# A change to a kernel

A Trainium2 kernel in Tile for eight cores. Each change is traced through the code before it is run; then its result is given, and at the end why.

## The reference

~~~python
import jax, jax.numpy as jnp
from jax import lax
import numpy as np
D_MODEL = 1024
BATCH = 1
SEQ = 1024
DEPTH = 1
GRID_W = 64
N_ATT_HEADS = 8
ATT_HEAD_DIM = 64
D_ATT = N_ATT_HEADS * ATT_HEAD_DIM
WIN_H_MAX = 8
WIN_W = 16
Q_BLOCK_W = 16
KV_BLOCK_W = Q_BLOCK_W + WIN_W
N_COL_BLOCKS = GRID_W // Q_BLOCK_W
D_REC = D_MODEL
N_REC_BLOCKS = 16
REC_BLOCK = D_REC // N_REC_BLOCKS
CONV_W = 4
LRU_C = 8.0
N_DIR = 2
D_FF = 4 * D_MODEL
EPS = 1e-6
D_IN = 3 * D_ATT + 2 * D_REC + 2 * D_MODEL
SPLITS = [int(v) for v in np.cumsum([D_ATT, D_ATT, D_ATT, D_REC, D_REC, D_MODEL])]
kernel_name = "hybrid_natten_rglru_gated_encoder"
def rms_norm(x, g):
    x32 = x.astype(jnp.float32)
    y = x32 * lax.rsqrt(jnp.mean(x32 * x32, axis=-1, keepdims=True) + EPS)
    return (y * g.astype(jnp.float32)).astype(x.dtype)
def neighbourhood_attention(q, k, v, rpb):
    b, s, h, dh = q.shape
    rows = s // GRID_W
    kh = min(WIN_H_MAX, rows)
    r = np.arange(rows)
    row_start = np.clip(r - kh // 2, 0, rows - kh)
    row_idx = row_start[:, None] + np.arange(kh)[None, :]
    n = np.arange(N_COL_BLOCKS)
    col_start = np.clip(n * Q_BLOCK_W - WIN_W // 2, 0, GRID_W - KV_BLOCK_W)
    col_idx = col_start[:, None] + np.arange(KV_BLOCK_W)[None, :]
    qc = n[:, None] * Q_BLOCK_W + np.arange(Q_BLOCK_W)[None, :]
    win_start = np.clip(qc - WIN_W // 2, 0, GRID_W - WIN_W)
    kc = col_idx[:, None, :]
    valid = (kc >= win_start[..., None]) & (kc < win_start[..., None] + WIN_W)
    d_row = row_idx - r[:, None] + (WIN_H_MAX - 1)
    d_col = np.clip(kc - qc[..., None], -(WIN_W - 1), WIN_W - 1) + (WIN_W - 1)
    scale = ATT_HEAD_DIM ** -0.5
    q_blk = (q * scale).reshape(b, rows, N_COL_BLOCKS, Q_BLOCK_W, h, dh).transpose(0, 4, 1, 2, 3, 5)
    k_grid = k.reshape(b, rows, GRID_W, h, dh).transpose(0, 3, 1, 2, 4)
    v_grid = v.reshape(b, rows, GRID_W, h, dh).transpose(0, 3, 1, 2, 4)
    ri = row_idx[:, None, :, None]
    ci = col_idx[None, :, None, :]
    kg = k_grid[:, :, ri, ci]
    vg = v_grid[:, :, ri, ci]
    scores = jnp.einsum('bhrnqd,bhrnikd->bhrnqik', q_blk, kg).astype(jnp.float32)
    bias = rpb.astype(jnp.float32)[:, d_row[:, None, None, :, None], d_col[None, :, :, None, :]]
    scores = scores + bias[None]
    scores = jnp.where(valid[:, :, None, :], scores, -1e30)
    probs = jax.nn.softmax(scores, axis=(-2, -1)).astype(v.dtype)
    out = jnp.einsum('bhrnqik,bhrnikd->bhrnqd', probs, vg)
    return out.transpose(0, 2, 3, 4, 1, 5).reshape(b, s, h * dh)
def centred_depthwise_conv(u, w, bias):
    s = u.shape[1]
    left = CONV_W // 2
    right = CONV_W - 1 - left
    up = jnp.pad(u, ((0, 0), (left, right), (0, 0)))
    out = bias
    for j in range(CONV_W):
        out = out + up[:, j:j + s] * w[j]
    return out
def block_diag_linear(u, w, b):
    bsz, s, c = u.shape
    ub = u.reshape(bsz, s, N_REC_BLOCKS, REC_BLOCK)
    return jnp.einsum('bsnc,ncd->bsnd', ub, w).reshape(bsz, s, c) + b
def rg_lru(u, w_a, b_a, w_i, b_i, lam, reverse):
    r_gate = jax.nn.sigmoid(block_diag_linear(u, w_a, b_a)).astype(jnp.float32)
    i_gate = jax.nn.sigmoid(block_diag_linear(u, w_i, b_i))
    log_a = -LRU_C * r_gate * jax.nn.softplus(-lam.astype(jnp.float32))
    a = jnp.exp(log_a)
    mult = jnp.sqrt(jnp.maximum(-jnp.expm1(2.0 * log_a), 0.0))
    bx = mult * (i_gate * u).astype(jnp.float32)
    def combine(c1, c2):
        a1, b1 = c1
        a2, b2 = c2
        return a1 * a2, a2 * b1 + b2
    _, h = lax.associative_scan(combine, (a, bx), axis=1, reverse=reverse)
    return h.astype(u.dtype)
def setup_float32(seed: int = 0) -> dict:
    key = jax.random.key(0)
    ks = jax.random.split(key, 20)
    f32 = jnp.float32
    nrm = lambda k, shape, fan_in: jax.random.normal(k, shape, f32) * (fan_in ** -0.5)
    x = jax.random.normal(ks[0], (BATCH, SEQ, D_MODEL), f32)
    ln1_g = 1.0 + 0.05 * jax.random.normal(ks[1], (DEPTH, D_MODEL), f32)
    w_in = nrm(ks[2], (DEPTH, D_MODEL, D_IN), D_MODEL)
    b_in = 0.02 * jax.random.normal(ks[3], (DEPTH, D_IN), f32)
    rpb = 0.02 * jax.random.normal(ks[4], (DEPTH, N_ATT_HEADS, 2 * WIN_H_MAX - 1, 2 * WIN_W - 1), f32)
    w_att_o = nrm(ks[5], (DEPTH, D_ATT, D_MODEL), D_ATT)
    conv_w = nrm(ks[6], (DEPTH, CONV_W, D_REC), CONV_W)
    conv_b = 0.02 * jax.random.normal(ks[7], (DEPTH, D_REC), f32)
    w_rg_a = nrm(ks[8], (DEPTH, N_DIR, N_REC_BLOCKS, REC_BLOCK, REC_BLOCK), REC_BLOCK)
    b_rg_a = 0.02 * jax.random.normal(ks[9], (DEPTH, N_DIR, D_REC), f32)
    w_rg_i = nrm(ks[10], (DEPTH, N_DIR, N_REC_BLOCKS, REC_BLOCK, REC_BLOCK), REC_BLOCK)
    b_rg_i = 0.02 * jax.random.normal(ks[11], (DEPTH, N_DIR, D_REC), f32)
    a_c = jax.random.uniform(ks[12], (DEPTH, N_DIR, D_REC), f32, 0.9, 0.999)
    a0 = a_c ** (1.0 / LRU_C)
    lru_lambda = jnp.log(a0) - jnp.log1p(-a0)
    w_rec_o = nrm(ks[13], (DEPTH, D_REC, D_MODEL), D_REC)
    w_out = nrm(ks[14], (DEPTH, D_MODEL, D_MODEL), D_MODEL)
    ln2_g = 1.0 + 0.05 * jax.random.normal(ks[15], (DEPTH, D_MODEL), f32)
    w_ff1 = nrm(ks[16], (DEPTH, D_MODEL, D_FF), D_MODEL)
    w_ff2 = nrm(ks[17], (DEPTH, D_FF, D_MODEL), D_FF)
    lnf_g = 1.0 + 0.05 * jax.random.normal(ks[18], (D_MODEL,), f32)
    return {"x": x, "ln1_g": ln1_g, "w_in": w_in, "b_in": b_in, "rpb": rpb,
            "w_att_o": w_att_o, "conv_w": conv_w, "conv_b": conv_b,
            "w_rg_a": w_rg_a, "b_rg_a": b_rg_a, "w_rg_i": w_rg_i, "b_rg_i": b_rg_i,
            "lru_lambda": lru_lambda, "w_rec_o": w_rec_o, "w_out": w_out,
            "ln2_g": ln2_g, "w_ff1": w_ff1, "w_ff2": w_ff2, "lnf_g": lnf_g}
def reference_float32(x, ln1_g, w_in, b_in, rpb, w_att_o, conv_w, conv_b, w_rg_a, b_rg_a,
              w_rg_i, b_rg_i, lru_lambda, w_rec_o, w_out, ln2_g, w_ff1, w_ff2, lnf_g):
    b, s, _ = x.shape
    for l in range(DEPTH):
        h = rms_norm(x, ln1_g[l])
        z = h @ w_in[l] + b_in[l]
        q, k, v, u, y_branch, g_att, g_rec = jnp.split(z, SPLITS, axis=-1)
        q = q.reshape(b, s, N_ATT_HEADS, ATT_HEAD_DIM)
        k = k.reshape(b, s, N_ATT_HEADS, ATT_HEAD_DIM)
        v = v.reshape(b, s, N_ATT_HEADS, ATT_HEAD_DIM)
        y_att = neighbourhood_attention(q, k, v, rpb[l]) @ w_att_o[l]
        u = centred_depthwise_conv(u, conv_w[l], conv_b[l])
        h_fwd = rg_lru(u, w_rg_a[l, 0], b_rg_a[l, 0], w_rg_i[l, 0], b_rg_i[l, 0], lru_lambda[l, 0], False)
        h_bwd = rg_lru(u, w_rg_a[l, 1], b_rg_a[l, 1], w_rg_i[l, 1], b_rg_i[l, 1], lru_lambda[l, 1], True)
        y_rec = ((h_fwd + h_bwd) * jax.nn.gelu(y_branch)) @ w_rec_o[l]
        mixed = jax.nn.sigmoid(g_att) * y_att + jax.nn.sigmoid(g_rec) * y_rec
        x = x + mixed @ w_out[l]
        h2 = rms_norm(x, ln2_g[l])
        x = x + jnp.square(jax.nn.relu(h2 @ w_ff1[l])) @ w_ff2[l]
    return rms_norm(x, lnf_g)
_drawn_inputs = setup_float32
def setup_float32(seed=0):
    import zlib
    import numpy as np
    out = dict(_drawn_inputs(seed))
    spreads = {}
    factors = {'rpb': 37.053, 'b_rg_a': 34.065, 'b_rg_i': 25.203}
    for name, (base, spread) in spreads.items():
        noise = np.random.default_rng([zlib.crc32(name.encode()), seed]).standard_normal(out[name].shape)
        drawn = base * np.exp(spread * noise) if base else spread * noise
        out[name] = __import__('jax').numpy.asarray(drawn.astype(out[name].dtype))
    for name, factor in factors.items():
        out[name] = (out[name] * factor).astype(out[name].dtype)
    return out
def setup_inputs():
    return {k: jnp.asarray(v).astype(jnp.bfloat16) for k, v in setup_float32(0).items()}
def reference(**inputs):
    out = reference_float32(**{k: v.astype(jnp.float32) for k, v in inputs.items()})
    return jax.tree.map(lambda v: v.astype(jnp.bfloat16), out)
~~~

## The kernel

This version passes the check below. Lines that stand in the diff are not repeated here, as marked.

~~~python
import concourse.bass as bass
from concourse import mybir
from concourse.masks import make_identity
BF = mybir.dt.bfloat16
F32 = mybir.dt.float32
AF = mybir.ActivationFunctionType
OP = mybir.AluOpType
AX = mybir.AxisListType
C8 = ("core_a", "core_b", "hbm")
EPS = 1e-6
NEG = -1e30
def input_shard_spec():
    return {
        "x": (None, C8, None),
        "rpb": (None, C8, None, None),
        "conv_w": (None, None, C8),
        "conv_b": (None, C8),
        "w_rg_a": (None, None, C8, None, None),
        "b_rg_a": (None, None, C8),
        "w_rg_i": (None, None, C8, None, None),
        "b_rg_i": (None, None, C8),
        "lru_lambda": (None, None, C8),
    }
def kernel(tc, ins, outs):
    nc = tc.nc
    G = [list(range(8))]
    V, S, T, P = nc.vector, nc.scalar, nc.tensor, nc.gpsimd
    import contextlib
    es = contextlib.ExitStack()
    with es:
        es.enter_context(tc.manual_schedule())
# ... lines 32 to 43 stand in the diff
                              reason="weight load pacing")
        attR = keep.tile([64, 8, 128], BF, name="attR")
        recR = keep.tile([128, 8, 128], BF, name="recR")
        gaR = keep.tile([128, 8, 128], BF, name="gaR")
        grR = keep.tile([128, 8, 128], BF, name="grR")
        xs = keep.tile([128, 1024], BF, name="xs")
        ident = keep.tile([128, 128], BF, name="ident")
        ident2 = keep.tile([128, 128], BF, name="ident2")
        cols = keep.tile([128, 48], F32, name="cols")
        halfc = keep.tile([128, 48], F32, name="halfc")
        ssq = keep.tile([128, 8], F32, name="ssq")
        epst = keep.tile([128, 1], F32, name="epst")
        quart = keep.tile([128, 1], F32, name="quart")
        bq8 = keep.tile([128, 1], F32, name="bq8")
        sp = keep.tile([128, 4, 2], F32, name="sp")
        n4 = keep.tile([128, 2], F32, name="n4")
        sm = keep.tile([128, 8, 4], F32, name="sm")
        fin = keep.tile([128, 8], F32, name="fin")
        rows1 = p1.tile([8, 128], BF, name="rows1")
        rows = p1.tile([48, 128], BF, name="rows")
        diagr = p1.tile([128, 128], BF, name="diagr")
        junk = p1.tile([128, 1024], BF, name="junk")
        zero = p1.tile([128, 512], BF, name="zero")
        hown = p1.tile([128, 8, 128], BF, name="hown")
        diag = p1.tile([128, 4, 128], BF, name="diag")
        wg = p1.tile([128, 4, 128], BF, name="wg")
        sel = p1.tile([128, 4, 2, 128], BF, name="sel")
        wqk = p1.tile([128, 8, 2, 64], BF, name="wqk")
        wv = p1.tile([128, 8, 64], BF, name="wv")
        vnat = p1.tile([128, 8, 64], BF, name="vnat")
        upad = p1.tile([128, 1028], BF, name="upad")
        bias_ = [p1.tile([128, 1552], BF, name=f"bias{h}") for h in range(2)]
        bias = [b[:, 0:1536].rearrange("p (n k) -> p n k", n=4) for b in bias_]
        qT = p1.tile([64, 1024], BF, name="qT")
        kT = p1.tile([64, 1024], BF, name="kT")
        vsb = p1.tile([128, 4, 4, 64], BF, name="vsb")
        prs = [p1.tile([128, 384], BF, name=f"pr{i}") for i in range(4)]
        pTs = [p1.tile([128, 3, 128], BF, name=f"pT{i}") for i in range(4)]
        attT = p1.tile([64, 1024], BF, name="attT")
        ta = [p1.tile([128, 1024], F32, name=f"ta{d}") for d in range(2)]
        ti = [p1.tile([128, 1024], BF, name=f"ti{d}") for d in range(2)]
        a2 = [p1.tile([128, 1024], F32, name=f"a2{d}") for d in range(2)]
        wu = p1.tile([128, 1024], F32, name="wu")
        uc = p1.tile([128, 1024], BF, name="uc")
        gy = p1.tile([128, 1024], BF, name="gy")
        rec = p1.tile([128, 1024], BF, name="rec")
        wi = [p1.tile([128, 8, 128], BF, name=f"wi{s}") for s in range(4)]
        hT = [p1.tile([128, 8, 256], BF, name=f"hT{j}") for j in range(4)]
        gt = [junk, p1.tile([128, 1024], BF, name="gt1")]
        watt = wm.tile([128, 4, 1024], BF, name="watt", offset=0)
        wrec = wm.tile([128, 8, 1024], BF, name="wrec", offset=8192)
        wout = wm.tile([128, 8, 1024], BF, name="wout", offset=24576)
        w1 = [wp.tile([128, 8, 512], BF, name=f"w1_{m}") for m in range(8)]
        tb = dram.tile([4, 16, 15, 32], BF, name="tb")
        neg = rec[0:64, 0:480]
        V.memset(neg, NEG)
        V.memset(epst[:], EPS)
        V.memset(rows[:], 0.0)
        V.memset(zero[:], 0.0)
# ... lines 103 to 158 stand in the diff
            return bass.AP(tensor=tap.tensor, offset=tap.offset + off, ap=dims)
        def rpap(off, dims):
            return bass.AP(tensor=rp.tensor, offset=rp.offset + off, ap=dims)
        CS, NS = 480, 7680
        for n in (1, 2):
            nc.sync.dma_start(out=tbap(n * NS, [[CS + 1, 16], [32, 15], [1, 16]]),
                              in_=rpap(7, [[0, 16], [31, 15], [1, 16]]))
        nc.sync.dma_start(out=tbap(0, [[32, 15], [CS, 8], [1, 16]]),
                          in_=rpap(15, [[31, 15], [-1, 8], [1, 16]]))
        nc.sync.dma_start(out=tbap(8 * CS, [[CS + 1, 8], [32, 15], [1, 16]]),
                          in_=rpap(7, [[0, 8], [31, 15], [1, 16]]))
        nc.sync.dma_start(out=tbap(3 * NS + 8, [[CS + 1, 8], [32, 15], [1, 16]]),
# ... lines 171 to 176 stand in the diff
                nc.gpsimd.dma_start(
                    out=wg[b * 64:(b + 1) * 64, 2 * gi:2 * gi + 2, b * 64:(b + 1) * 64],
                    in_=ins[nm][0][:, b].rearrange("d c e -> c d e"),
                )
        for h in range(2):
            V.memset(bias_[h][:], NEG)
            for rl in range(8):
# ... lines 184 to 190 stand in the diff
        pst = psum.tile([128, 48], BF, tag="bank", name="pst")
        T.transpose(pst[:], rows[:], ident[0:48, 0:48])
        V.tensor_copy(cols[:, 0:16], pst[:, 0:16])
        V.tensor_copy(cols[:, 24:48], pst[:, 24:48])
        V.tensor_scalar(halfc[:, 0:16], cols[:, 0:16], 0.5, None, OP.mult)
        V.tensor_scalar(bq8[:], cols[:, 0:1], 0.125, None, OP.mult)
        lam = cols[:, 14:16]
        V.tensor_scalar(sp[:, 0], lam, -1.0, 0.0, OP.mult, OP.max)
        V.scalar_tensor_tensor(sp[:, 1], lam, -1.0, lam, OP.mult, OP.min)
        for j in range(4):
            V.tensor_scalar(diag[:, j, :], ident[:], cols[:, 5 + j:6 + j], None, OP.mult)
        S.activation(sp[:, 1], sp[:, 1], AF.Exp)
        S.activation(sp[:, 2], sp[:, 1], AF.Ln, bias=1.0)
        V.tensor_tensor(sp[:, 3], sp[:, 0], sp[:, 2], OP.add)
# ... lines 205 to 211 stand in the diff
            for par in range(2):
                P.tensor_copy(sel[:, n, par, par * 64:(par + 1) * 64].rearrange("p (r c) -> p r c", r=2),
                              ident[:].rearrange("p (r c) -> p r c", r=2)[:, :, c0:c0 + 32])
        P.tensor_scalar(ident2[:], ident[:], 2.0, None, OP.mult)
        for j in range(4):
            cc.wait_inc(cc.sems[j], inc, acquire=[hT[j][:]])
        def zmm(ps, w, j, n, kk):
            return T.matmul(ps[:].rearrange("p (a b) -> p a b", a=4), w,
                            hT[j][:, 4 * n:4 * n + 4, kk * 128:(kk + 1) * 128],
                            start=(j == 0 and kk == 0), stop=(j == 3 and kk == 1))
        Ms = [lambda k: wi[0][:, k, :], lambda k: wqk[:, k].rearrange("p s c -> p (s c)")]
        zps = [[bank(f"z{m}{n}") for n in range(2)] for m in range(2)]
        for j in range(4):
            for m in range(2):
                for n in range(2):
                    for kk in range(2):
                        zmm(zps[m][n], Ms[m](2 * j + kk), j, n, kk)
# ... lines 229 to 236 stand in the diff
            return d
        ld(wv[:], w_qkv[:, :, 2, bass.ds(pid * 64, 64)], gathered)
        for s in range(1, 4):
# ... lines 240 to 251 stand in the diff
            sl = slice(n * 512, (n + 1) * 512)
            S.activation(qT[:, sl].rearrange("p (m r c) -> p r m c", m=4, r=8)[:, ::-1],
                         zps[1][n][0:64, :].rearrange("p (r m c) -> p r m c", r=8, m=4), AF.Identity, bias=bq8[0:64], scale=0.125)
            S.activation(kT[:, sl], zps[1][n][64:128, :], AF.Identity, bias=cols[64:128, 0:1])
        for n in range(2):
            cb = bank(f"cv{n}")
            for j in range(4):
                T.matmul(cb[:], diag[:, j, :], upad[:, n * 512 + j:n * 512 + j + 512], start=(j == 0), stop=(j == 3))
            V.tensor_scalar(uc[:, n * 512:(n + 1) * 512], cb[:], cols[:, 9:10], None, OP.add)
        vb = bank("vb")
        def vproj(r0):
            for R in range(r0, r0 + 4):
                for k in range(8):
                    j, kk = divmod(k, 2)
                    T.matmul(vb[:, R * 64:(R + 1) * 64], hT[j][:, R, kk * 128:(kk + 1) * 128], wv[:, k, :],
                             start=(k == 0), stop=(k == 7))
        cstart = [0, 8, 24, 32]
# ... lines 269 to 287 stand in the diff
                T.transpose(pt_[:, t, :], pr[:, t * 128:(t + 1) * 128], ident[:])
            V.tensor_copy(pTs[i % 4][:], pt_[:])
        def pv(i):
            h, n = divmod(i, 4)
            if n == 0:
                avs[h] = bank(f"av{h}")
            for t in range(3):
                T.matmul(avs[h][0:64, n * 128:(n + 1) * 128], vsb[:, h + t, n, :], pTs[i % 4][:, t, :],
                         start=(t == 0), stop=(t == 2))
        def attout(h):
            V.tensor_scalar(
                attT[:, h * 512:(h + 1) * 512].rearrange("p (r n c) -> p n r c", r=8, n=4)[:, :, ::-1],
                avs[h][0:64, :].rearrange("p (n r c) -> p n r c", n=4, r=8), cols[0:64, 32:33], None, OP.add)
        def gates(d):
            for dst, gi in ((ta[d], 0), (ti[d], 1)):
                for n in range(2):
                    sl = slice(n * 512, (n + 1) * 512)
# ... lines 305 to 333 stand in the diff
                n = 2 * n2 + nn
                for par in range(2):
                    T.matmul(vk[:, nn * 256:(nn + 1) * 256].rearrange("p (g d) -> p g d", g=4), sel[:, n, par, :],
                             vnat[:].rearrange("p (g t) d -> p g t d", t=2)[:, :, par, :],
# ... lines 338 to 393 stand in the diff
        w2 = [p2.tile([128, 4, 1024], BF, name=f"w2_{g}") for g in range(8)]
        lnf = p2.tile([128, 1024], BF, name="lnf")
        attK = p2.tile([128, 4, 128], BF, name="attK")
        mix = p2.tile([128, 8, 128], BF, name="mix")
        t1 = [p2.tile([128, 256], F32, name=f"t1{g}") for g in range(4)]
        t2 = [p2.tile([128, 256], F32, name=f"t2{g}") for g in range(2)]
        x2 = p2.tile([128, 1024], F32, name="x2")
        x2b = p2.tile([128, 1024], BF, name="x2b")
        x2T = p2.tile([128, 8, 128], BF, name="x2T")
        junk2 = p2.tile([128, 512], BF, name="junk2")
        act = wm.tile([128, 32, 128], BF, name="act", offset=0)
# ... lines 405 to 424 stand in the diff
        for g in range(4):
            yr = bank(f"yr{g}")
            for m in (2 * g, 2 * g + 1):
# ... lines 428 to 435 stand in the diff
                for k in ks:
                    T.matmul(po[n][:], mix[:, k, :], wout[:, k, n * 512:(n + 1) * 512], start=False, stop=(k == 7))
# ... lines 438 to 444 stand in the diff
                            cols[:, 24 + 2 * q:26 + 2 * q].unsqueeze(2).broadcast_to([128, 2, 128]), OP.mult)
        for n in range(2):
            sl = slice(n * 512, (n + 1) * 512)
            V.tensor_scalar(x2[:, sl], po[n][:], 0.5, None, OP.mult)
            S.activation(junk2[:], x2[:, sl], AF.Square, accum_out=ssq[:, 3 + n:4 + n])
        V.tensor_tensor(ssq[:, 3:4], ssq[:, 3:4], ssq[:, 4:5], OP.add)
        V.tensor_scalar(ssq[:, 3:4], ssq[:, 3:4], 1.0 / 1024, EPS, OP.mult, OP.add)
        V.reciprocal(ssq[:, 5:6], ssq[:, 3:4])
        for mg in range(8):
            fb = bank(f"f{mg}")
            for mi in range(4):
                for k in range(8):
                    T.matmul(fb[:, mi * 128:(mi + 1) * 128], w1[mg][:, k, mi * 128:(mi + 1) * 128], x2T[:, k, :],
                             start=(k == 0), stop=(k == 7))
            rl_ = rls[mg % 2]
            S.activation(rl_[:], fb[:], AF.Relu)
            V.tensor_tensor(act[:, 4 * mg:4 * mg + 4].rearrange("p a b -> p (a b)"), rl_[:], rl_[:], OP.mult)
        S.activation(fin[:, 3:4], epst[:], AF.Sqrt)
        y = wm.tile([128, 1024], F32, name="y", offset=8192)
        yl = wm.tile([128, 1024], F32, name="yl", offset=12288)
        ob = wm.tile([128, 1024], BF, name="ob", offset=16384)
        allo = wm.tile([128, 8, 1024], BF, name="allo", offset=18432)
        pf = [bank(f"pf{n}") for n in range(2)]
        def ff2(n, k):
            T.matmul(pf[n][:], act[:, k, :], w2[k // 4][:, k % 4, n * 512:(n + 1) * 512], start=(k == 0), stop=(k == 31))
        for k in range(24):
            for n in range(2):
                ff2(n, k)
        for n in range(2):
            sl = slice(n * 512, (n + 1) * 512)
            for k in range(24, 32):
                ff2(n, k)
            V.scalar_tensor_tensor(y[:, sl], pf[n][:], ssq[:, 5:6], x2[:, sl], OP.mult, OP.add)
            S.activation(junk2[:], y[:, sl], AF.Square, accum_out=ssq[:, 6 + n:7 + n])
            (P if n == 0 else V).tensor_tensor(yl[:, sl], y[:, sl], lnf[:, sl], OP.mult)
        V.tensor_tensor(fin[:, 0:1], ssq[:, 6:7], ssq[:, 7:8], OP.add)
        S.activation(fin[:, 1:2], fin[:, 0:1], AF.Sqrt, scale=1.0 / 1024, bias=epst[:])
        V.reciprocal(fin[:, 2:3], fin[:, 1:2])
        S.activation(ob[:, 0:512], yl[:, 0:512], AF.Copy, scale=fin[:, 2:3])
        V.tensor_scalar(ob[:, 512:1024], yl[:, 512:1024], fin[:, 2:3], None, OP.mult)
        with tc.collective(replica_groups=G, shared_outs=[allo[:]], sems=1) as c2:
            inc = c2.remote_dma_broadcast_einops(allo[:], ob[:], remote_sem=c2.sems[0], repeat="R p f -> S p R f")
            c2.wait_inc(c2.sems[0], inc, acquire=[allo[:]])
        nc.sync.dma_start(out=outs[0][0].rearrange("(k p) c -> p k c", p=128), in_=allo[:])
~~~

## The check

Each version is built for the chip and then run in the instruction-level simulator with its race detector on. The run must end, and the outputs must be finite and agree with the reference within bounds. A version can fail by a data race, a semaphore race, a deadlock, NaN or inf, wrong values, a read of memory that it has not written, or a refusal by the build. The simulator fills memory that was never written with NaN and refuses most reads of bytes that still belong to an earlier tile. Tile gives a tile its slot at its first write; tiles of one tag take their slots in the order in which the code first writes them, while other ready work may be reordered; a deadlock over slots is found when the kernel is built.

## Change 1, to the kernel above

~~~diff
--- before.py
+++ after.py
@@ -32,12 +32,14 @@
         wp = es.enter_context(tc.sbuf_pool(name="wp", bufs=1))
         wm = es.enter_context(tc.sbuf_pool(name="wm", bufs=1))
         keep = es.enter_context(tc.sbuf_pool(name="keep", bufs=1))
-        psum = es.enter_context(tc.psum_pool(name="psum", bufs=8))
+        psum = es.enter_context(tc.psum_pool(name="psum", bufs=5))
         dram = es.enter_context(tc.tile_pool(name="dram", bufs=1, space=bass.MemoryType.DRAM))
         ph1 = tc.sbuf_pool(name="ph1", bufs=1)
         p1 = ph1.__enter__()
         def bank(name):
             return psum.tile([128, 512], F32, tag="bank", name=name)
+        def scbank(name):
+            return psum.tile([128, 512], F32, tag="sc", bufs=3, name=name)
         def after(inst, other):
             tc.add_manual_dep(inst.ins, other.ins.name,
                               mybir.DependencyInfo(mybir.DependencyClass.Sync, mybir.DependencyReason.DATA),
@@ -103,56 +105,29 @@
         V.memset(quart[:], 0.25)
         V.memset(upad[:, 0:2], 0.0)
         V.memset(upad[:, 1026:1028], 0.0)
+        nc.scalar.dma_start(out=xs[:], in_=ins["x"][0])
+        pid = nc.sync.partition_id()
         make_identity(nc, ident[:])
         S.activation(fin[:, 0:1], epst[:], AF.Sqrt)
-        nc.sync.dma_start(out=xs[:], in_=ins["x"][0])
-        nc.sync.dma_start(out=rows1[:], in_=ins["ln1_g"][0].rearrange("(a c) -> a c", c=128))
-        nc.sync.dma_start(out=rows[14:16, :], in_=ins["lru_lambda"][0])
-        nc.sync.dma_start(out=rows[12:14, :], in_=ins["b_rg_i"][0])
-        nc.sync.dma_start(out=tb[:].rearrange("n c d k -> (n c) (d k)"), in_=neg)
-        pid = nc.sync.partition_id()
         w_in = ins["w_in"][0].rearrange("(k p) c -> p k c", p=128)
         w_big = w_in[:, :, 1536:5632].rearrange("p k (s c) -> p k s c", s=4)
         w_qkv = w_in[:, :, 0:1536].rearrange("p k (s c) -> p k s c", s=3)
         b_in = ins["b_in"]
         bqkv = b_in[:, 0:1536].rearrange("o (s c) -> o s c", s=3)
         nc.sync.dma_start(out=wi[0][:], in_=w_big[:, :, 0, bass.ds(pid * 128, 128)])
+        nc.gpsimd.dma_start(out=tb[:].rearrange("n c d k -> (n c) (d k)"), in_=neg)
+        nc.gpsimd.dma_start(out=rows1[:], in_=ins["ln1_g"][0].rearrange("(a c) -> a c", c=128))
         for s in range(2):
             nc.sync.dma_start(out=wqk[:, :, s, :], in_=w_qkv[:, :, s, bass.ds(pid * 64, 64)])
-        nc.sync.dma_start(out=rows[1:5, :], in_=b_in[0, 1536:5632].rearrange("(s c) -> s c", s=4)[:, bass.ds(pid * 128, 128)])
-        nc.sync.dma_start(out=rows[0:1, :].rearrange("o (s c) -> o s c", s=2), in_=bqkv[:, 0:2, bass.ds(pid * 64, 64)])
-        nc.sync.dma_start(out=rows[32:33, 0:64], in_=bqkv[:, 2, bass.ds(pid * 64, 64)])
+        nc.gpsimd.dma_start(out=rows[14:16, :], in_=ins["lru_lambda"][0])
         nc.gpsimd.dma_start(out=rows[24:32, :], in_=ins["ln2_g"][0].rearrange("(a c) -> a c", c=128))
         nc.gpsimd.dma_start(out=rows[5:9, :], in_=ins["conv_w"][0])
         nc.gpsimd.dma_start(out=rows[9:10, :], in_=ins["conv_b"][:])
         nc.gpsimd.dma_start(out=rows[10:12, :], in_=ins["b_rg_a"][0])
-        wb = bank("warm")
-        for _ in range(9):
-            T.matmul(wb[:], zero[:, 0:128], zero[:], start=True, stop=True)
-        S.activation(junk[:, 0:512], xs[:, 0:512], AF.Square, accum_out=ssq[:, 0:1])
-        V.scalar_tensor_tensor(hown[:, 4:8, :].rearrange("p a b -> p (a b)"), xs[:, 512:1024], 1.0, xs[:, 512:1024],
-                               OP.mult, OP.mult, accum_out=ssq[:, 7:8])
-        V.tensor_tensor(ssq[:, 0:1], ssq[:, 0:1], ssq[:, 7:8], OP.add)
-        S.activation(ssq[:, 1:2], ssq[:, 0:1], AF.Sqrt, scale=1.0 / 1024, bias=epst[:])
-        pst1 = psum.tile([128, 8], BF, tag="bank", name="pst1")
-        T.transpose(pst1[:], rows1[:], ident[0:8, 0:8])
-        V.tensor_copy(cols[:, 16:24], pst1[:])
-        V.reciprocal(ssq[:, 2:3], ssq[:, 1:2])
-        V.tensor_scalar(diagr[:], ident[:], ssq[:, 2:3], None, OP.mult)
-        ccm = tc.collective(
-            replica_groups=G, sems=8,
-            shared_outs=[t[:] for t in hT] + [attR[:], recR[:], gaR[:], grR[:]])
-        cc = ccm.__enter__()
-        for j in range(4):
-            ph = psum.tile([128, 2, 128], F32, tag="bank", name=f"ph{j}")
-            for kk in range(2):
-                T.matmul(ph[:, kk, :], xs[:, (2 * j + kk) * 128:(2 * j + kk + 1) * 128], diagr[:], start=True, stop=True)
-            V.tensor_tensor(hown[:, 2 * j:2 * j + 2, :], ph[:],
-                            cols[:, 16 + 2 * j:18 + 2 * j].unsqueeze(2).broadcast_to([128, 2, 128]), OP.mult)
-            inc = cc.remote_dma_broadcast_einops(
-                hT[j][:], hown[:, 2 * j:2 * j + 2, :].rearrange("p k f -> p (k f)"),
-                remote_sem=cc.sems[j], repeat="R p f -> S p R f")
-        gathered = cc.last_trigger
+        nc.gpsimd.dma_start(out=rows[12:14, :], in_=ins["b_rg_i"][0])
+        nc.sync.dma_start(out=rows[1:5, :], in_=b_in[0, 1536:5632].rearrange("(s c) -> s c", s=4)[:, bass.ds(pid * 128, 128)])
+        nc.sync.dma_start(out=rows[0:1, :].rearrange("o (s c) -> o s c", s=2), in_=bqkv[:, 0:2, bass.ds(pid * 64, 64)])
+        nc.sync.dma_start(out=rows[32:33, 0:64], in_=bqkv[:, 2, bass.ds(pid * 64, 64)])
         tap = tb[:]
         rp = ins["rpb"][0, 0]
         def tbap(off, dims):
@@ -171,6 +146,33 @@
                           in_=rpap(7, [[0, 8], [31, 15], [1, 16]]))
         nc.sync.dma_start(out=tbap(8 * CS + 3 * NS + 16, [[32, 15], [CS, 8], [1, 16]]),
                           in_=rpap(7, [[31, 15], [-1, 8], [1, 16]]))
+        wb = bank("warm")
+        for _ in range(5):
+            T.matmul(wb[:], zero[:, 0:128], zero[:], start=True, stop=True)
+        S.activation(junk[:, 0:512], xs[:, 0:512], AF.Square, accum_out=ssq[:, 0:1])
+        V.scalar_tensor_tensor(hown[:, 4:8, :].rearrange("p a b -> p (a b)"), xs[:, 512:1024], 1.0, xs[:, 512:1024],
+                               OP.mult, OP.mult, accum_out=ssq[:, 7:8])
+        V.tensor_tensor(ssq[:, 0:1], ssq[:, 0:1], ssq[:, 7:8], OP.add)
+        S.activation(ssq[:, 1:2], ssq[:, 0:1], AF.Sqrt, scale=1.0 / 1024, bias=epst[:])
+        pst1 = psum.tile([128, 8], BF, tag="bank", name="pst1")
+        T.transpose(pst1[:], rows1[:], ident[0:8, 0:8])
+        V.reciprocal(ssq[:, 2:3], ssq[:, 1:2])
+        V.tensor_scalar(diagr[:], ident[:], ssq[:, 2:3], None, OP.mult)
+        V.tensor_copy(cols[:, 16:24], pst1[:])
+        ccm = tc.collective(
+            replica_groups=G, sems=8,
+            shared_outs=[t[:] for t in hT] + [attR[:], recR[:], gaR[:], grR[:]])
+        cc = ccm.__enter__()
+        for j in range(4):
+            ph = psum.tile([128, 2, 128], F32, tag="bank", name=f"ph{j}")
+            for kk in range(2):
+                T.matmul(ph[:, kk, :], xs[:, (2 * j + kk) * 128:(2 * j + kk + 1) * 128], diagr[:], start=True, stop=True)
+            V.tensor_tensor(hown[:, 2 * j:2 * j + 2, :], ph[:],
+                            cols[:, 16 + 2 * j:18 + 2 * j].unsqueeze(2).broadcast_to([128, 2, 128]), OP.mult)
+            inc = cc.remote_dma_broadcast_einops(
+                hT[j][:], hown[:, 2 * j:2 * j + 2, :].rearrange("p k f -> p (k f)"),
+                remote_sem=cc.sems[j], repeat="R p f -> S p R f")
+        gathered = cc.last_trigger
         P.memset(wg[:], 0.0)
         for b in range(2):
             for gi, nm in enumerate(("w_rg_a", "w_rg_i")):
@@ -184,7 +186,7 @@
                 R = 8 * h + rl
                 rs = min(max(R - 4, 0), 8)
                 k0, d0 = rs - 4 * h, rs - R + 7
-                (nc.sync if h == 0 else nc.gpsimd).dma_start(
+                nc.sync.dma_start(
                     out=bias[h][(7 - rl) * 16:(8 - rl) * 16, :, k0 * 32:(k0 + 8) * 32],
                     in_=tap[:, :, d0:d0 + 8, :].rearrange("n c d k -> c n (d k)"),
                 )
@@ -205,7 +207,7 @@
         V.tensor_scalar(n4[:], sp[:, 3], -4.0, None, OP.mult)
         S.activation(fin[:, 1:2], epst[:], AF.Tanh)
         wb2 = bank("warm2")
-        for _ in range(6):
+        for _ in range(8):
             T.matmul(wb2[:], zero[:, 0:128], zero[:], start=True, stop=True)
         P.memset(sel[:], 0.0)
         for n, c0 in enumerate((0, 8, 24, 32)):
@@ -229,8 +231,8 @@
         stream = []
         def ld(out, in_, extra=None):
             d = nc.sync.dma_start(out=out, in_=in_)
-            if len(stream) >= 3:
-                after(d, stream[-3])
+            if len(stream) >= 4:
+                after(d, stream[-4])
             if extra is not None:
                 after(d, extra)
             stream.append(d)
@@ -240,12 +242,12 @@
             ld(wi[s][:], w_big[:, :, s, bass.ds(pid * 128, 128)])
         for t, nm, kt in ((watt, "w_att_o", 4), (wrec, "w_rec_o", 8), (wout, "w_out", 8)):
             v = ins[nm][0].rearrange("(k p) c -> p k c", p=128)
-            for k in range(0, kt, 2):
-                ld(t[:, k:k + 2], v[:, k:k + 2])
+            for k in range(kt):
+                ld(t[:, k], v[:, k])
         v1 = ins["w_ff1"][0].rearrange("(k p) c -> p k c", p=128)
         for m in range(8):
-            for kh in range(2):
-                ld(w1[m][:, 4 * kh:4 * kh + 4], v1[:, 4 * kh:4 * kh + 4, m * 512:(m + 1) * 512])
+            for kq in range(4):
+                ld(w1[m][:, 2 * kq:2 * kq + 2], v1[:, 2 * kq:2 * kq + 2, m * 512:(m + 1) * 512])
         for n in range(2):
             V.tensor_scalar(upad[:, 2 + n * 512:2 + (n + 1) * 512], zps[0][n][:], cols[:, 1:2], None, OP.add)
         for n in range(2):
@@ -269,19 +271,20 @@
         sc = {}
         def scores(i):
             h, n = divmod(i, 4)
-            sc[i] = bank(f"sc{i}")
+            sc[i] = scbank(f"sc{i}")
             c0 = cstart[n]
             T.matmul(sc[i][:, 0:384], ident[:], bias[h][:, n, :], start=True, stop=False)
             kv = kT[:].rearrange("p (r c) -> p r c", c=64)[:, 4 * h:4 * h + 12, c0:c0 + 32]
             T.matmul(sc[i][:, 0:384].rearrange("p (a b) -> p a b", b=32), qT[:, i * 128:(i + 1) * 128], kv, start=False, stop=True)
             V.tensor_reduce(sm[:, i, 0:1], sc[i][:, 0:384], AX.X, OP.max, negate=True)
-        def softm(i):
-            pr = prs[i % 4]
-            S.activation(pr[:], sc[i][:, 0:384], AF.Exp, bias=sm[:, i, 0:1], accum_out=sm[:, i, 1:2])
+        def expo(i):
+            S.activation(prs[i % 4][:], sc[i][:, 0:384], AF.Exp, bias=sm[:, i, 0:1], accum_out=sm[:, i, 1:2])
+        def norm(i):
             V.reciprocal(sm[:, i, 2:3], sm[:, i, 1:2])
-            P.tensor_scalar(pr[:], pr[:], sm[:, i, 2:3], None, OP.mult)
+            V.tensor_scalar(prs[i % 4][:], prs[i % 4][:], sm[:, i, 2:3], None, OP.mult)
         avs = {}
         def pt(i):
+            norm(i)
             pr = prs[i % 4]
             pt_ = psum.tile([128, 3, 128], BF, tag="bank", name=f"ptp{i}")
             for t in range(3):
@@ -305,29 +308,36 @@
                     gp = bank(f"g{gi}{d}{n}")
                     T.matmul(gp[:], wg[:, 2 * gi + d, :], uc[:, sl], start=True, stop=True)
                     S.activation(dst[:, sl], gp[:], AF.Tanh, bias=halfc[:, 10 + 2 * gi + d:11 + 2 * gi + d], scale=0.5)
-            V.scalar_tensor_tensor(ti[d][:], ti[d][:], 1.0, uc[:], OP.add, OP.mult)
+            P.tensor_tensor(wu[:], ti[d][:], uc[:], OP.mult)
+            P.tensor_tensor(ti[d][:], wu[:], uc[:], OP.add)
         def zhalf(w, n, name):
             ps = bank(name)
             for k in range(8):
                 zmm(ps, w[:, k, :], k // 2, n, k % 2)
             return ps
-        def decay(d):
-            S.activation(ta[d][:], ta[d][:], AF.Exp, bias=n4[:, d:d + 1], scale=n4[:, d:d + 1])
-            P.tensor_scalar(ta[d][:], ta[d][:], 1.0, None, OP.min)
         def zy(n):
             V.tensor_scalar(gy[:, n * 512:(n + 1) * 512], zhalf(wi[1], n, f"zy{n}")[:], cols[:, 2:3], None, OP.add)
+        def square(d):
+            V.tensor_scalar(ta[d][:], ta[d][:], 1.0, None, OP.min)
+            V.tensor_tensor(a2[d][:], ta[d][:], ta[d][:], OP.mult)
+        scores(0)
+        expo(0)
+        scores(1)
+        gates(0)
+        expo(1)
         vproj(0)
-        gates(0)
+        gates(1)
+        scores(2)
+        for d in range(2):
+            S.activation(ta[d][:], ta[d][:], AF.Exp, bias=n4[:, d:d + 1], scale=n4[:, d:d + 1])
+        scores(3)
         vproj(4)
-        gates(1)
-        S.copy(vnat[:].rearrange("p r d -> p (r d)"), vb[:])
-        scores(0)
-        scores(1)
-        decay(0)
-        decay(1)
+        V.tensor_copy(vnat[:].rearrange("p r d -> p (r d)"), vb[:])
+        expo(2)
+        expo(3)
+        square(0)
+        square(1)
         zy(0)
-        scores(2)
-        scores(3)
         for n2 in range(2):
             vk = bank(f"vk{n2}")
             for nn in range(2):
@@ -338,56 +348,61 @@
                              start=(par == 0), stop=(par == 1))
             V.tensor_copy(vsb[:, :, 2 * n2:2 * n2 + 2, :].rearrange("p g n d -> p n g d"),
                           vk[:].rearrange("p (n g d) -> p n g d", n=2, g=4))
-        for i in range(4):
-            softm(i)
-            if i < 2:
-                V.tensor_tensor(a2[i][:], ta[i][:], ta[i][:], OP.mult)
+        for d in range(2):
+            S.activation(a2[d][:], a2[d][:], AF.Sqrt, bias=quart[:], scale=-0.25)
         zy(1)
+        scores(4)
+        hdir = [rec, ti[1]]
+        def recur(d):
+            V.tensor_tensor(wu[:], ti[d][:], a2[d][:], OP.mult)
+            if d == 0:
+                V.tensor_tensor_scan(hdir[d][:], ta[d][:], wu[:], 0.0, OP.mult, OP.add)
+            else:
+                V.tensor_tensor_scan(hdir[d][:, ::-1], ta[d][:, ::-1], wu[:, ::-1], 0.0, OP.mult, OP.add)
+        gps = [zhalf(wi[2], 0, "zga0"), zhalf(wi[2], 1, "zga1")]
+        for n in range(2):
+            S.activation(gt[0][:, n * 512:(n + 1) * 512], gps[n][:], AF.Tanh, bias=halfc[:, 3:4], scale=0.5)
+        for n in range(2):
+            S.activation(gy[:, n * 512:(n + 1) * 512], gy[:, n * 512:(n + 1) * 512], AF.Gelu_apprx_tanh)
+        recur(0)
+        scores(5)
+        scores(6)
+        expo(4)
         pt(0)
         for i in range(4):
-            scores(4 + i)
             if i < 3:
                 pt(i + 1)
             pv(i)
-            softm(4 + i)
         attout(0)
-        for d in range(2):
-            S.activation(a2[d][:], a2[d][:], AF.Sqrt, bias=quart[:], scale=-0.25)
-        for n in range(2):
-            S.activation(gy[:, n * 512:(n + 1) * 512], gy[:, n * 512:(n + 1) * 512], AF.Gelu_apprx_tanh)
-        gps = [zhalf(wi[2], 0, "zga0")]
+        expo(5)
+        recur(1)
+        gps = [zhalf(wi[3], 0, "zgr0")]
+        scores(7)
+        gps.append(zhalf(wi[3], 1, "zgr1"))
+        for n in range(2):
+            S.activation(gt[1][:, n * 512:(n + 1) * 512], gps[n][:], AF.Tanh, bias=halfc[:, 4:5], scale=0.5)
+        expo(6)
+        expo(7)
+        V.tensor_tensor(rec[:], rec[:], ti[1][:], OP.add)
+        V.tensor_tensor(rec[:], rec[:], gy[:], OP.mult)
         pt(4)
         for i in range(4, 8):
             if i < 7:
                 pt(i + 1)
             pv(i)
         attout(1)
-        gps.append(zhalf(wi[2], 1, "zga1"))
-        hdir = [rec, ti[1]]
-        for d in range(2):
-            V.tensor_tensor(wu[:], ti[d][:], a2[d][:], OP.mult)
-            if d == 0:
-                V.tensor_tensor_scan(hdir[d][:], ta[d][:], wu[:], 0.0, OP.mult, OP.add)
-            else:
-                V.tensor_tensor_scan(hdir[d][:, ::-1], ta[d][:, ::-1], wu[:, ::-1], 0.0, OP.mult, OP.add)
-        V.tensor_tensor(rec[:], rec[:], ti[1][:], OP.add)
-        V.tensor_tensor(rec[:], rec[:], gy[:], OP.mult)
         def a2a(dst, src, sem):
             return cc.remote_dma_broadcast_einops(
                 dst[:], src[:].rearrange("p (s f) -> p s f", s=8), remote_sem=cc.sems[sem],
                 rearrange="R p S f -> S p R f")
-        i5 = a2a(attR, attT, 5)
-        for n in range(2):
-            S.activation(gt[0][:, n * 512:(n + 1) * 512], gps[n][:], AF.Tanh, bias=halfc[:, 3:4], scale=0.5)
         i6 = a2a(gaR, gt[0], 6)
-        cc.wait_inc(cc.sems[5], i5, acquire=[attR[:]])
-        cc.wait_inc(cc.sems[6], i6, acquire=[gaR[:]])
-        for n in range(2):
-            S.activation(gt[1][:, n * 512:(n + 1) * 512], zhalf(wi[3], n, f"zgr{n}")[:], AF.Tanh, bias=halfc[:, 4:5], scale=0.5)
         i4 = a2a(recR, rec, 4)
         i7 = a2a(grR, gt[1], 7)
+        i5 = a2a(attR, attT, 5)
         cc.wait_inc(cc.sems[4], i4, acquire=[recR[:]])
+        cc.wait_inc(cc.sems[6], i6, acquire=[gaR[:]])
         cc.wait_inc(cc.sems[7], i7, acquire=[grR[:]])
+        cc.wait_inc(cc.sems[5], i5, acquire=[attR[:]])
         ccm.__exit__(None, None, None)
         ph1.__exit__(None, None, None)
         p2 = es.enter_context(tc.sbuf_pool(name="p2", bufs=1, reuse_waits="tile"))
@@ -405,20 +420,10 @@
         rls = [p2.tile([128, 512], BF, name=f"rl{i}") for i in range(2)]
         v2 = ins["w_ff2"][0].rearrange("(k p) c -> p k c", p=128)
         for g in range(8):
-            for kh in range(2):
-                ld(w2[g][:, 2 * kh:2 * kh + 2], v2[:, 4 * g + 2 * kh:4 * g + 2 * kh + 2])
+            for k in range(4):
+                ld(w2[g][:, k], v2[:, 4 * g + k])
         ld(lnf[:], ins["lnf_g"][:].unsqueeze(0).broadcast_to([128, 1024]))
         ar = attR[:].rearrange("p (a b) f -> p a b f", b=2)
-        V.tensor_copy(attK[0:64], ar[:, :, 0, :])
-        V.tensor_copy(attK[64:128], ar[:, :, 1, :])
-        yab = [bank(f"ya{h}") for h in range(2)]
-        for m in range(8):
-            for k in range(4):
-                T.matmul(yab[m // 4][:, (m % 4) * 128:(m % 4 + 1) * 128], watt[:, k, m * 128:(m + 1) * 128], attK[:, k, :],
-                         start=(k == 0), stop=(k == 3))
-        for g in range(4):
-            V.scalar_tensor_tensor(t1[g][:], gaR[:, 2 * g:2 * g + 2].rearrange("p a b -> p (a b)"), 1.0,
-                                   yab[g // 2][:, (g % 2) * 256:(g % 2 + 1) * 256], OP.add, OP.mult)
         po = [bank(f"po{n}") for n in range(2)]
         for n in range(2):
             T.matmul(po[n][:], ident2[:], xs[:, n * 512:(n + 1) * 512], start=True, stop=False)
@@ -428,8 +433,19 @@
                 for k in range(8):
                     T.matmul(yr[:, (m % 2) * 128:(m % 2 + 1) * 128], wrec[:, k, m * 128:(m + 1) * 128], recR[:, k, :],
                              start=(k == 0), stop=(k == 7))
-            V.scalar_tensor_tensor(t2[g % 2][:], grR[:, 2 * g:2 * g + 2].rearrange("p a b -> p (a b)"), 1.0,
+            V.scalar_tensor_tensor(t1[g][:], grR[:, 2 * g:2 * g + 2].rearrange("p a b -> p (a b)"), 1.0,
                                    yr[:, 0:256], OP.add, OP.mult)
+            if g == 1:
+                V.tensor_copy(attK[0:64], ar[:, :, 0, :])
+                V.tensor_copy(attK[64:128], ar[:, :, 1, :])
+        for g in range(4):
+            ya = scbank(f"ya{g}")
+            for m in (2 * g, 2 * g + 1):
+                for k in range(4):
+                    T.matmul(ya[:, (m % 2) * 128:(m % 2 + 1) * 128], watt[:, k, m * 128:(m + 1) * 128], attK[:, k, :],
+                             start=(k == 0), stop=(k == 3))
+            V.scalar_tensor_tensor(t2[g % 2][:], gaR[:, 2 * g:2 * g + 2].rearrange("p a b -> p (a b)"), 1.0,
+                                   ya[:, 0:256], OP.add, OP.mult)
             V.tensor_tensor(mix[:, 2 * g:2 * g + 2].rearrange("p a b -> p (a b)"), t1[g][:], t2[g % 2][:], OP.add)
         for ks in (range(0, 6), range(6, 8)):
             for n in range(2):
@@ -438,7 +454,7 @@
         for q in range(4):
             n = q // 2
             S.activation(x2b[:, q * 256:(q + 1) * 256], po[n][:, (q % 2) * 256:(q % 2 + 1) * 256], AF.Copy, scale=0.5)
-            px = psum.tile([128, 2, 128], BF, tag="bank", name=f"px{q}")
+            px = psum.tile([128, 2, 128], BF, tag="sc", bufs=3, name=f"px{q}")
             for t in range(2):
                 T.transpose(px[:, t, :], x2b[:, (2 * q + t) * 128:(2 * q + t + 1) * 128], ident[:])
             V.tensor_tensor(x2T[:, 2 * q:2 * q + 2, :], px[:],
~~~

### Trace

1. Hunks in order.
- PSUM pool goes from 8 to 5 slots for tag "bank"; `scbank` adds tag "sc" with 3.
- x load moves to the scalar queue; the `neg`→`tb`, `rows1`, `rows[14:16]` and `rows[12:14]` loads move to gpsimd; the `tb` patches come ahead of the norm and the gather.
- The warm-up loops become 5 and 8 matmuls; the hT gather block moves whole.
- The bias loads all go on sync.
- `ld` paces at 4 with smaller pieces of watt, wrec, wout, w1, w2.
- `softm` splits into `expo` and `norm`; `norm` is called in `pt` and uses V instead of P.
- `gates` forms ti through `wu` on P; `decay` becomes an inline Exp plus `square`.
- Attention and recurrence are re-sequenced; `prs`, `sc`, `sm`, `gt`, `rec`, `a2` are touched.
- The all-to-alls go out in order 6, 4, 7, 5 and the waits are 4, 6, 7, 5.
- Phase 2 does wrec first (`t1`), then watt (`t2`, "sc"); `px` moves to "sc".

2. PSUM total: each [128, 512] F32 tile is 2 KiB per partition, one bank. 5 + 3 = 8, and the Trainium skill's PSUM page gives 8 banks. The BF `px` is 512 bytes and fits inside an "sc" slot.

3. Can "bank" jam with 5 slots? warm, pst1 and ph0..3 each finish before the next few are needed. z00, z01, z10, z11 hold four slots and are read by the upad, qT and kT writes before cv0. vb takes its slot at its first write, in `vproj(0)`, and holds it through `gates(1)`, whose four tiles use the other four, each read at once by Tanh. zy0, vk0, vk1, zy1 are each read next. zga0 and zga1 are read by the two Tanh lines. In the pt/pv loop, av0 plus two ptp tiles makes three. zgr0 and zgr1 come after `attout(0)`. In phase 2, po0 and po1 plus yr leave slack; f tiles and pf0, pf1 follow. No cycle.

4. Can "sc" jam with 3? sc0, sc1, sc2 are written first; sc3 needs sc0, which `expo(0)` read earlier in the code. sc4 needs sc1, read by `expo(1)`. sc5 and sc6 need sc2 and sc3, read by `expo(2)` and `expo(3)`. sc7 needs sc4, read by `expo(4)` before it. ya0..3 and px0..3 each have a V reader right behind them. The slots turn over.

5. Does the queue change on `tb` lose an order? The fill is now on gpsimd and the patches on sync. The DMA page says that two DMAs are not ordered even on one queue, so the order needs a completion wait either way. The overlapping accesses of `tb` are traced, and Tile makes that wait. In the code before, bias reads on gpsimd already crossed from patches on sync. `neg` sits in `rec`, whose next write is the scan in `recur(0)`, a tracked write after read.

6. New operands on GpSimd: `P.tensor_tensor(wu[:], ti[d][:], uc[:], OP.mult)` and the add into `ti[d]` have all operands in SBUF. Value: ti·uc + uc equals (ti+1)·uc. `wu` is reused by gates(1) and by recur, with tracked dependences. The V `norm` and `square` are in SBUF too.

7. Recurrence order: `square(d)` clips ta and fills a2 after the Exp; Sqrt of a2 comes before `recur(0)`; gy is filled by zy(0) and zy(1) before Gelu. `recur(1)` writes ti[1] after `wu` has consumed it. rec then sums both and is multiplied by gy before the send on semaphore 4. Each of semaphores 4..7 has one sender call and one wait.

8. Does each probability block survive until `pt` reads it? The buffers are `prs = [... for i in range(4)]`, unchanged. `expo(i)` writes `prs[i % 4]`; `pt(i)` calls `norm(i)`, then transposes `prs[i % 4]` into pTs.
Trips as coded:
- expo(0)→prs[0], expo(1)→prs[1], expo(2)→prs[2], expo(3)→prs[3].
- Then `recur(0)`, `scores(5)`, `scores(6)`, `expo(4)`: 4 % 4 = 0, so prs[0] is overwritten with the exponentials of block 4.
- Only then `pt(0)`: `norm(0)` multiplies prs[0] by 1/sm[:,0,1], the sum of block 0, and transposes block 4's data into pTs[0].
No earlier reader of prs[0] exists: in the printed order `pt(0)` is the first call of `pt`, and `norm` is called nowhere else.

9. Could scheduling put `pt(0)` before `expo(4)`? The dependences follow the traced order: `expo(4)` writes prs[0] before `norm(0)` reads it, so that is a read after write and is enforced. The fault occurs on every schedule, and nothing about it is unordered, so it is no race.

10. Consequences by block: `pv(0)` multiplies vsb[:, 0..2, 0] by block 4's weights, scaled by block 0's inverse sum. Later `pt(4)` runs `norm(4)` on prs[0], which already carries the factor of block 0, so block 4 is divided twice. For block 5, `expo(5)` comes after `attout(0)` and so after pt(1): sound. Likewise 6 and 7 follow pt(2) and pt(3). Middle trip i=2: prs[2] holds block 2 until pt(2): sound.

11. Size of the error: blocks 0 and 4 are 256 of the 1024 query positions, on every core and so for every head. Scores carry rpb scaled by 37.053, so the weights are sharply peaked and the peaks of h=0 and h=1 differ per row. Each accum sum includes exp(0)=1 at the maximum, so it lies between 1 and 384 and the wrong scales stay finite. attT feeds watt, the gate, wout and the residual, so a quarter of the output rows are off by a sizeable part of the attention branch.

12. Phase 2 in brief: t1 now holds the wrec product and t2 the watt product; mix is their sum, unchanged. attK is written at g == 1, before the ya matmuls, after the wait on semaphore 5. px and x2T keep their order.

13. Weighing: slots, queues and semaphores close in steps 2 to 7. Step 8 leaves a finite, ordered overwrite of prs[0], certain on every schedule. The run is expected to end, with wrong attention in blocks 0 and 4.

Verdict before the run: it gives wrong values (chance of passing: 3 in 100).

### Result

The version gave wrong values.

~~~text
AssertionError: relative error 5.988858e-02 > 2e-2
assert 0.05988858113565332 < 0.02
~~~

## Trying a fix

Step 8 found this fault. The relative error 5.988858e-02 against the bound 2e-2 is the finite error of blocks 0 and 4, because `expo(4)` stands before `pt(0)` on `prs[0]`. The repair must read block 0 first; swapping the two lines does that without another buffer.

~~~diff
--- before.py
+++ after.py
@@ -368,6 +368,6 @@
         scores(5)
         scores(6)
+        pt(0)
         expo(4)
-        pt(0)
         for i in range(4):
             if i < 3:
~~~

`norm(0)` and the three transposes now read block 0 before `expo(4)` overwrites `prs[0]`, and `pt(4)` finds block 4 unscaled. `expo(5)`, `expo(6)` and `expo(7)` already follow `pt(1)`, `pt(2)` and `pt(3)`. No slot count changes: `sc4`, `sc5` and `sc6` fill the three "sc" slots, and `expo(4)` still precedes `scores(7)`. The remaining risk is a second fault in the left-out lines that the first one hid, which looks small. Chance of passing: 93 in 100.

The patched version passed the check.

The run confirms that swapping `expo(4)` and `pt(0)` is enough to pass the check; the patched version was not run on a chip. The patch cures the fault and keeps the split of `softm`. It gives up only issuing `expo(4)` ahead of `pt(0)`: that exponential now waits for block 0's transposes. Another cure would be a fifth probability buffer, if SBUF has room for it, with `expo`, `norm` and `pt` indexed modulo 5; no run tested it.

## Why change 1 failed

The rule comes from the code: a buffer that is reused modulo 4 may be refilled only after its earlier block has been consumed. In the starting kernel the first `pt` call stood before the loop and `softm(4 + i)` came after `pv(i)` in it, so each `pt(i)` preceded the refill of its buffer. A chip running the failing version would make the same overwrite, since the program's own order asks for it (not run).

The trace in hindsight. Step 8 decided it, and steps 8 and 9 hold: an ordered overwrite fits a message of wrong values and not of a race. Step 10's double scaling and step 11's 256 of 1024 recount correctly. Step 11's "sharply peaked" does not follow from the rpb factor: rpb is drawn with a spread of 0.02, so 37.053 times that is a bias spread of only about 0.74. The verdict does not need it, since the lost block and the extra factor damage flat weights too; the error, about three times the bound, settles only that the damage is large enough. The patched version keeps the slots, queues and semaphores that steps 2 to 7 closed, so the simulator's check does not object to them; that settles nothing about the chip.

To carry over. When writes into buffers that the code rotates by index are issued ahead, as the exponentials of the split softmax are here, list for each rotating buffer the call that refills it and the last call that reads the earlier block, and check that the reader comes first in code order.
